# A change to a kernel

A Trainium2 kernel in raw Bass. Each change is traced through the code before it is run; then its result is given, and at the end why.

## The inputs

From the reference program:

~~~python
D_MODEL = 1024
BATCH = 1
SEQ = 256
DEPTH = 2
GRID_W = 64
N_HEADS = 8
KV_HEADS = 2
HEAD_DIM = 64
Q_PER_KV = N_HEADS // KV_HEADS
AXIS_DIM = HEAD_DIM // 2
ROPE_THETA = 10000.0
Q_BLOCK = 128
Q_DIM = N_HEADS * HEAD_DIM
KV_DIM = KV_HEADS * HEAD_DIM
CONV_CH = D_MODEL // 2
CONV_WIDTH = 31
IN_PROJ_DIM = Q_DIM + 2 * KV_DIM + 2 * CONV_CH
MIX_DIM = Q_DIM + CONV_CH
POOL_WINDOWS = (2, 4, 8, 16)
POOL_GROUPS = len(POOL_WINDOWS)
POOL_GC = D_MODEL // POOL_GROUPS
FFN_DIM = 2816
N_EXPERTS = 8
TOP_K = 2
EXPERT_DIM = 3584
PLE_DIM = 256
EPS = 1e-6
kernel_name = "hybrid_attn_conv_pool_moe_encoder"
_drawn_inputs = setup_inputs
def setup_inputs(seed: int = 0) -> dict:
    key = jax.random.key(seed)
    ks = iter(jax.random.split(key, 40))
    n_even = (DEPTH + 1) // 2
    n_odd = DEPTH // 2
    f32 = jnp.float32
    def nrm(shape, scale):
        return jax.random.normal(next(ks), shape, f32) * scale
    def gain(shape):
        return 1.0 + 0.05 * jax.random.normal(next(ks), shape, f32)
    return {
        "x": nrm((BATCH, SEQ, D_MODEL), 1.0),
        "p": nrm((DEPTH, BATCH, SEQ, PLE_DIM), 1.0),
        "norm_mix": gain((DEPTH, D_MODEL)),
        "norm_ffn": gain((DEPTH, D_MODEL)),
        "w_in": nrm((n_even, D_MODEL, IN_PROJ_DIM), D_MODEL ** -0.5),
        "q_norm": gain((n_even, HEAD_DIM)),
        "k_norm": gain((n_even, HEAD_DIM)),
        "conv_w": nrm((n_even, CONV_WIDTH, CONV_CH), CONV_WIDTH ** -0.5),
        "conv_b": nrm((n_even, CONV_CH), 0.02),
        "conv_ln_g": gain((n_even, CONV_CH)),
        "conv_ln_b": nrm((n_even, CONV_CH), 0.02),
        "w_out": nrm((n_even, MIX_DIM, D_MODEL), MIX_DIM ** -0.5),
        "ffn_wg": nrm((n_even, D_MODEL, FFN_DIM), D_MODEL ** -0.5),
        "ffn_wu": nrm((n_even, D_MODEL, FFN_DIM), D_MODEL ** -0.5),
        "ffn_wd": nrm((n_even, FFN_DIM, D_MODEL), FFN_DIM ** -0.5),
        "pool_w": nrm((n_odd, POOL_GROUPS, POOL_GC, POOL_GC), POOL_GC ** -0.5),
        "pool_scale": gain((n_odd, D_MODEL)),
        "router_w": nrm((n_odd, D_MODEL, N_EXPERTS), D_MODEL ** -0.5),
        "moe_wg": nrm((n_odd, N_EXPERTS, D_MODEL, EXPERT_DIM), D_MODEL ** -0.5),
        "moe_wu": nrm((n_odd, N_EXPERTS, D_MODEL, EXPERT_DIM), D_MODEL ** -0.5),
        "moe_wd": nrm((n_odd, N_EXPERTS, EXPERT_DIM, D_MODEL), EXPERT_DIM ** -0.5),
        "ple_norm": gain((DEPTH, D_MODEL)),
        "ple_gate_w": nrm((DEPTH, D_MODEL, D_MODEL), D_MODEL ** -0.5),
        "ple_proj": nrm((DEPTH, PLE_DIM, D_MODEL), PLE_DIM ** -0.5),
    }
def setup_inputs(seed=0):
    import zlib
    import numpy as np
    out = dict(_drawn_inputs(seed))
    spreads = {}
    factors = {'q_norm': 5.538, 'k_norm': 8.0, 'conv_b': 2.82, 'conv_ln_b': 3.522, 'ple_norm': 2.721}
    for name, (base, spread) in spreads.items():
        noise = np.random.default_rng([zlib.crc32(name.encode()), seed]).standard_normal(out[name].shape)
        drawn = base * np.exp(spread * noise) if base else spread * noise
        out[name] = __import__('jax').numpy.asarray(drawn.astype(out[name].dtype))
    for name, factor in factors.items():
        out[name] = (out[name] * factor).astype(out[name].dtype)
    return out
~~~

## The kernel

This version passes the check below. Parts that the changes do not touch are left out, as marked.

~~~python
import concourse.bass as bass
import numpy as np
from concourse import mybir
F32 = mybir.dt.float32
F32R = mybir.dt.float32r
I32 = mybir.dt.int32
U32 = mybir.dt.uint32
ALU = mybir.AluOpType
ACT = mybir.ActivationFunctionType
AX = mybir.AxisListType
P = 128
D = 1024
SEQ = 256
T = SEQ // P
KT = D // P
GRID_W = 64
HEADS, KV_HEADS, HEAD_DIM = 8, 2, 64
HALF = HEAD_DIM // 2
QK = (HEADS + KV_HEADS) * HEAD_DIM
CONV_CH, CONV_W = 512, 31
# ... lines 21 to 28 left out
ROWS = 4
PIECE = 1024
CHUNK = 4 * PIECE
RING = 7
AHEAD = 4
# ... lines 34 to 37 left out
C_IDENT, C_IOTA, C_MEAN, C_ONES, C_BEFORE, C_COS, C_SIN, C_TOKEN, C_ROW, C_END = 0, 128, 256, 384, 512, 640, 704, 768, 770, 778
# ... lines 39 to 61 left out
        if j >= 1:
            out.append(("moe_wd", j - 1))
    return out
# ... lines 65 to 70 stand in the diff
PE_TAPS = tuple((3, k) for k in range(CONV_W)) + tuple((2, k) for k in range(SHARED, CONV_W))
EARLY_TAPS = tuple((c, k) for k in range(EARLY_ROWS) for c in range(2))
LATE_PAIRS = tuple((c, k) for k in range(EARLY_ROWS, CONV_W) for c in range(2))
LATE_TAPS = sorted([((n + 0.5) / len(LATE_PAIRS), t) for n, t in enumerate(LATE_PAIRS)]
# ... lines 75 to 82 left out
ND, NX = len(DENSE), len(EXPERT)
GROUPS = EF // COLS
XP = 4 * NX
# ... lines 86 to 99 left out
    before = [m for m in range(n) if slot_of(m) == slot_of(n)]
    return FIRST[before[-1] + 1] if before else None
XSLOT = [slot_of(ND + i) for i in range(NX)]
XFILL = [sum(dmas_of(m) for m in range(1, ND) if slot_of(m) == XSLOT[i]) + 1 + sum(XSLOT[q] == XSLOT[i] for q in range(i))
         for i in range(NX)]
# ... lines 105 to 110 stand in the diff
def last_chunk(q):
    return max(i for i in range(NL) if LPIECE[i] <= q)
def kernel_program(nc, a, out):
    def sb(name, shape, dt=F32):
        return nc.alloc_sbuf_tensor(name, shape, dt)
    def sem(name):
        return nc.alloc_semaphore(name)
    ring = sb("ring", [P, RING, CHUNK])
    hi_ring = sb("hi_ring", [P, AHEAD, PIECE], F32R)
    lo_ring = sb("lo_ring", [P, AHEAD, PIECE], F32R)
    xT_hi = sb("xT_hi", [P, KT, SEQ], F32R)
    xT_lo = sb("xT_lo", [P, KT, SEQ], F32R)
    mT_hi = sb("mT_hi", [P, KT, SEQ], F32R)
    mT_lo = sb("mT_lo", [P, KT, SEQ], F32R)
    h = sb("h", [P, T, D])
    tok = sb("tok", [P, T, D])
    misc = sb("misc", [P, 2048])
    spread = sb("spread", [P, SEQ], F32R)
# ... lines 129 to 152 left out
    ident = cst[:, C_IDENT:C_IOTA]
# ... lines 154 to 198 left out
    pT_hi, pT_lo = p_views(mT_hi), p_views(mT_lo)
# ... lines 200 to 209 left out
    y_hi = [xT_hi[:, 4 * c:4 * c + 4, P:SEQ] for c in range(2)]
    y_lo = [xT_lo[:, 4 * c:4 * c + 4, P:SEQ] for c in range(2)]
    x_rows = nc.dram_tensor("x_rows", (SEQ, D), F32, kind="Internal").ap()
    y_rows = nc.dram_tensor("y_rows", (BLOCKS * P, D), F32, kind="Internal").ap()
    Y = nc.alloc_psum_tensor("Y", [P, 4, 512], F32)
    G = nc.alloc_psum_tensor("G", [P, 4, 512], F32)
    G8 = G[:, :, :].rearrange("p b (k n) -> p (b k) n", k=2)
    Y8 = Y[:, :, :].rearrange("p b (k n) -> p (b k) n", k=2)
    p_bank = [G8[:, 2:4, :], G8[:, 6:8, :]]
    xg_hi, xg_lo = xT_hi[:, :, 0:P], xT_lo[:, :, 0:P]
    xg_bank = (G[:, 3, :], Y[:, 2, :])
    aT_hi = mT_hi[:, :, 0:P].rearrange("p (b f) n -> p b f n", b=2)
    aT_lo = mT_lo[:, :, 0:P].rearrange("p (b f) n -> p b f n", b=2)
    slot_in = [sem(f"slot_in{i}") for i in range(RING)]
    hi_done, lo_done, pe_piece = sem("hi_done"), sem("lo_done"), sem("pe_piece")
    cst_in, vec_in, qk_gain_in = sem("cst_in"), sem("vec_in"), sem("qk_gain_in")
    first_in = [sem(f"first_in{s}") for s in range(4)]
# ... lines 227 to 233 stand in the diff
    qkv_copied, qk_ss, qk_std, qk_rot = sem("qkv_copied"), sem("qk_ss"), sem("qk_std"), sem("qk_rot")
    qk_tr, qk_tr_copied = sem("qk_tr"), sem("qk_tr_copied")
    sig_done, glu_done, pads_set = sem("sig_done"), sem("glu_done"), sem("pads_set")
# ... lines 237 to 246 left out
    ptok_tr, p_hi, p_lo, sig_gate, gated = sem("ptok_tr"), sem("p_hi"), sem("p_lo"), sem("sig_gate"), sem("gated")
    gate_add, half_sq, bias_set, band_scaled = sem("gate_add"), sem("half_sq"), sem("bias_set"), sem("band_scaled")
    pool_scaled, pooled = sem("pool_scaled"), sem("pooled")
    bank_done = sem("bank_done")
# ... lines 251 to 261 left out
    y_out, rows_made, pair_add = sem("y_out"), sem("rows_made"), sem("pair_add")
# ... lines 263 to 265 left out
    last_hi, last_lo, last_piece = sem("last_hi"), sem("last_lo"), sem("last_piece")
# ... lines 267 to 269 left out
    yhi_done, ylo_done, scat_mm = sem("yhi_done"), sem("ylo_done"), sem("scat_mm")
    chain_v = sem("chain_v")
    stored = sem("stored")
    w_in = a["w_in"][0].rearrange("(k p) n -> p k n", p=P)
    def dense_source(name, kind, j, pieces):
        if name == "w_in":
            c0, n = {"q": (0, 512), "kv": (512, 256)}[kind]
# ... lines 277 to 284 left out
        rows = m[j * ROWS * P:(j * ROWS + pieces) * P, :]
# ... lines 286 to 296 left out
    def _(sp):
        def load(n_slot, src, rows, width):
            dst = ring[:, n_slot, 0:rows * width].rearrange("p (r n) -> p r n", r=rows)
# ... lines 300 to 302 left out
        def load_ab(n, first, last, done):
            dst = ring[:, slot_of(n), :].rearrange("p (k h n) -> p k h n", k=KT, h=2)
            for half in range(2):
                at = 768 + half * CONV_CH + DENSE[n][2] * 256
# ... lines 307 to 321 left out
        def expert_loads(first, last, base):
            with sp.Fori(first, last) as it:
                for i, (name, j) in enumerate(EXPERT):
                    before = PB + 4 * (i - RING + 1) if i >= RING else FIRST[ND - RING + i + 1]
                    sp.wait_ge(lo_done, it * XP + before)
# ... lines 327 to 337 left out
        def last_load(i):
            src, rows, width = last_source(i)
            dst = ring[:, LSLOT[i], 0:rows * width].rearrange("p (r n) -> p r n", r=rows)
            sp.dma_start(dst, src).then_inc(last_in[LSLOT[i]] if i else slot_in[LSLOT[i]], 16)
        def last_head(done):
            for i in range(RING + 1):
                sp.wait_ge(lo_done, PB + done * XP + 4 * (i - RING + 1))
                last_load(i)
        expert_loads(0, MAIN, 0)
        sp.wait_ge(tabs_done, 1)
        n_most = sp.value_load(most[0:1, 0:1])
        with sp.If(n_most > P):
            expert_loads(MAIN, ITERS, MAIN)
            last_head(ITERS)
        with sp.Else():
            last_head(MAIN)
        for i in range(RING + 1, NL):
# ... lines 355 to 364 stand in the diff
        act.dma_start(vec[:, :], a["vectors"]).then_inc(vec_in, 16)
        def hi(n, chunk_sem=None, value=None, where=None):
            if chunk_sem is not None:
                act.wait_ge(chunk_sem, value)
            act.activation(hi_ring[:, n % AHEAD, :], where, ACT.Copy).then_inc(hi_done, 1)
        did = [0]
        def hi_upto(last):
            while did[0] <= min(last, PB - 1):
                n = did[0]
                c = max(m for m in range(ND) if FIRST[m] <= n)
                s = slot_of(c)
                if n >= AHEAD:
                    act.wait_ge(pe_piece, n - AHEAD + 1)
                if n >= PB - 2:
                    act.wait_ge(pool_scaled, 2 + 3 * (n - PB + 2))
                off = (n - FIRST[c]) * PIECE
                filled, value = (slot_in[s], 16 * fills_of(c)) if c else (first_in[n], 32)
                hi(n, filled, value, ring[:, s, off:off + PIECE])
                did[0] += 1
            for q in range(max(did[0] - PB, 0), last - PB + 1):
                act.wait_ge(pe_piece, PB + q - AHEAD + 1)
                hi(PB + q, slot_in[XSLOT[0]], 16 * XFILL[0], ring[:, XSLOT[0], q * PIECE:(q + 1) * PIECE])
                did[0] += 1
        def norm(i):
            act.activation(std[:, i, 0:1], eps[:, 0:1], ACT.Sqrt).then_inc(warm, 1)
            act.wait_ge(warm, i + 1)
            for t in range(T):
                act.wait_ge(h_ready, T * i + t + 1) if i else act.wait_ge(x_in[t], 16)
                act.activation(tok[:, t, :], h[:, t, :], ACT.Square, accum_out=ss[:, i, t:t + 1]).then_inc(ss_done, 1)
                act.wait_ge(ss_done, T * i + t + 1)
                act.activation(std[:, i, t:t + 1], ss[:, i, t:t + 1], ACT.Sqrt, bias=eps[:, 0:1], scale=1.0 / D).then_inc(std_done, 1)
        def norm_hi(i, bank=G8):
            for k in range(KT):
                act.wait_ge(tr_done, KT * i + (k | 1) + 1)
                act.activation(xT_hi[:, k, :], bank[:, k, :], ACT.Copy, scale=gains[:, i, k:k + 1]).then_inc(nhi_done, 1)
# ... lines 400 to 435 left out
        for u in range(2):
            half = slice(u * HEAD_DIM, (u + 1) * HEAD_DIM)
# ... lines 438 to 443 left out
        for i in range(HEADS + 2):
# ... lines 445 to 462 left out
            if i >= 3 and i % 2 == 1:
                c = (i - 3) // 2
                act.wait_ge(o_done, c + 1)
                act.activation(mT_hi[:, c, :], G[:, c % 2, 0:SEQ], ACT.Copy).then_inc(o_hi, 1)
        act.wait_ge(conv_mm, 1)
        act.activation(conv[:, 3, :], G[:, 3, 0:SEQ], ACT.Identity, bias=conv_b[:, 3:4]).then_inc(conv_out, 1)
        act.wait_ge(cent_done, 1)
        act.activation(ln_sq, conv, ACT.Square).then_inc(sq_done, 1)
        hi_upto(14 + AHEAD)
        act.wait_ge(var_mm, 1)
        act.activation(ln_std, G[:, 1, 0:SEQ], ACT.Sqrt, bias=eps[:, 0:1]).then_inc(lnstd_done, 1)
        act.wait_ge(lnn_done, 1)
        for c in range(CT + 1):
            if c < CT:
                act.activation(ln_out[:, c, :], conv[:, c, :], ACT.Silu, bias=ln_b[:, c:c + 1], scale=ln_g[:, c:c + 1]).then_inc(silu_c, 1)
            if c:
# ... lines 479 to 486 stand in the diff
        act.activation(factor_row, Y[:, 0, 0:SEQ], ACT.Copy).then_inc(factor_out, 1)
        def p_high(i):
            act.wait_ge(ptok_tr, i + 1)
            act.activation(pT_hi[i], p_bank[i].rearrange("p k (t n) -> p k t n", t=T), ACT.Copy).then_inc(p_hi, 1)
# ... lines 491 to 495 left out
        for n in range(6, ND):
# ... lines 497 to 507 left out
            if name == "ffn_wu":
                act.wait_ge(fmul, j + 1)
                b = 4 * (j % 2)
                act.activation(mT_hi[:, b:b + f, :], ffn_act[:, 0:f, :], ACT.Copy).then_inc(fhi, 1)
        def gate(gate_end):
            act.activation(unused[:, 0:1], eps[:, 0:1], ACT.Sigmoid)
            act.wait_ge(rstd_done, T * 3)
            for b in range(2 * T):
                t, c = b // 2, slice((b % 2) * 512, (b % 2 + 1) * 512)
                if b < 2 * T - 1:
                    act.wait_ge(bank_done, 3 * 2 + b + 1)
                else:
                    act.wait_ge(pe_piece, gate_end)
                act.activation(tok[:, t, c], Y[:, b, :], ACT.Sigmoid, scale=rstd[:, 2, t:t + 1]).then_inc(sig_gate, 1)
                if b == 2 * T - 1:
                    act.activation(std[:, 3, 0:1], eps[:, 0:1], ACT.Sqrt).then_inc(warm, 1)
                    act.wait_ge(warm, 4)
                    act.wait_ge(bias_set, 1)
                    act.activation(std[:, 3, 0:1], ss_half[:, 0, 1:2], ACT.Sqrt, bias=half_bias[:, 0:1], scale=1.0 / D).then_inc(std_done, 1)
                act.wait_ge(gate_add, b + 1)
                act.activation(tok[:, t, c], h[:, t, c], ACT.Square, accum_out=ss_half[:, t, b % 2:b % 2 + 1]).then_inc(half_sq, 1)
            act.wait_ge(half_sq, 2 * T)
            act.wait_ge(bias_set, 2)
            act.activation(std[:, 3, 1:2], ss_half[:, 1, 1:2], ACT.Sqrt, bias=half_bias[:, 1:2], scale=1.0 / D).then_inc(std_done, 1)
            act.sem_inc(ss_done, T)
        g0 = [n for n in range(ND) if DENSE[n][0] == "proj0"][0]
        norm_hi(2, Y8)
        for g, c0, c1, at in pool_scale:
# ... lines 536 to 589 left out
        def last(q):
# ... lines 591 to 596 left out
        def last_expert(done):
            for q in range(XP):
# ... lines 599 to 608 left out
                if name == "moe_wg" and s == 3:
# ... lines 610 to 613 left out
                    act.activation(x_act, G[:, 0, :], ACT.Silu).then_inc(last_silu, 1)
                if name == "moe_wu" and s == 3 and j == 3:
                    act.wait_ge(sp_mm, 1)
                    act.activation(spread[:, :], Y[:, 3, 0:SEQ], ACT.Copy).then_inc(sp_out, 1)
# ... lines 618 to 624 left out
            for q in range(XP + AHEAD + 1, LPIECE[NL]):
                last(q)
# ... lines 627 to 631 left out
        with act.Else():
            for half in range(2):
                gathered_hi(half, 2 * NE + 1 + half)
            experts(MAIN, ITERS, 1)
# ... lines 636 to 647 stand in the diff
        chain = [0]
        def link(ins):
            chain[0] += 1
            ins.then_inc(chain_v, 1)
            dve.wait_ge(chain_v, chain[0])
        def lo(n, where):
            dve.tensor_tensor(lo_ring[:, n % AHEAD, :], where, hi_ring[:, n % AHEAD, :].bitcast(F32),
                              ALU.subtract).then_inc(lo_done, 1)
        did = [0]
        def lo_upto(last):
# ... lines 658 to 670 left out
        def norm(i):
            for t in range(T):
                factor(i, t)
                dve.wait_ge(rstd_done, T * i + t + 1)
                dve.tensor_scalar(tok[:, t, :], h[:, t, :], rstd[:, i, t:t + 1], None, ALU.mult).then_inc(tok_done, 1)
        def norm_lo(i, bank=G8, first=0, last=KT):
            for k in range(first, last):
# ... lines 678 to 688 stand in the diff
        dve.sem_inc(h_ready, T)
        lo_upto(1)
        norm_lo(0, Y8)
        lo_upto(2 + AHEAD)
        def glu(half):
            c = slice(2 * half, 2 * half + 2)
            dve.wait_ge(sig_done, half + 1)
            dve.tensor_tensor(upad[:, c, PAD:PAD + SEQ], G8[:, c, :], sig_b, ALU.mult).then_inc(glu_done, 1)
            dve.wait_ge(glu_done, half + 1)
        def tap(c, k):
            if k == 0:
                dve.tensor_scalar(conv[:, c, :], upad[:, c, 0:SEQ], conv_w[:, c, 0:1], conv_b[:, c:c + 1],
                                  ALU.mult, ALU.add).then_inc(conv_v[c], 1)
            else:
                dve.wait_ge(conv_v[c], k)
                dve.scalar_tensor_tensor(out=conv[:, c, :], in0=upad[:, c, k:k + SEQ], scalar=conv_w[:, c, k:k + 1],
                                         in1=conv[:, c, :], op0=ALU.mult, op1=ALU.add).then_inc(conv_v[c], 1)
# ... lines 706 to 758 left out
        def o_low(c):
            dve.wait_ge(o_hi, c + 1)
            dve.tensor_tensor(mT_lo[:, c, :], G[:, c % 2, 0:SEQ], mT_hi[:, c, :].bitcast(F32), ALU.subtract).then_inc(o_lo, 1)
        nqk = qk_scale[:, 20:40].rearrange("p (t n) -> p n t", t=T)
        for i in range(HEADS + 2):
            if i < HEADS:
# ... lines 765 to 767 left out
                dve.tensor_tensor(s_small[:, 44 + 2 * b:46 + 2 * b], s_small[:, 40 + 2 * b:42 + 2 * b], nqk[:, i, :],
                                  ALU.mult).then_inc(neg_done, 1)
# ... lines 770 to 782 left out
        dve.tensor_tensor(conv[:, 2, :], conv[:, 2, :], G[:, 2, 0:SEQ], ALU.add).then_inc(conv_v[2], 1)
        dve.wait_ge(mean_mm, 1)
        dve.tensor_tensor(conv, conv, G[:, 0, 0:SEQ].unsqueeze(1).broadcast_to([P, CT, SEQ]), ALU.subtract).then_inc(cent_done, 1)
        lo_upto(14 + AHEAD)
        dve.wait_ge(lnstd_done, 1)
        link(dve.reciprocal(ln_rstd, ln_std))
        dve.tensor_tensor(conv, conv, ln_rstd.unsqueeze(1).broadcast_to([P, CT, SEQ]), ALU.mult).then_inc(lnn_done, 1)
        for c in range(CT):
            dve.wait_ge(c_hi, c + 1)
# ... lines 792 to 798 stand in the diff
            factor(1, t)
        dve.wait_ge(rstd_done, T * 2)
        for t in range(T):
            dve.tensor_scalar(factor_diag[:, t, :], ident, rstd[:, 1, t:t + 1], None, ALU.mult).then_inc(factor_d, 1)
        def p_low(i):
            dve.wait_ge(p_hi, i + 1)
            dve.tensor_tensor(pT_lo[i], p_bank[i].rearrange("p k (t n) -> p k t n", t=T), pT_hi[i].bitcast(F32),
                              ALU.subtract).then_inc(p_lo, 1)
        last_group = max(c[2] for c in DENSE if c[0] == "ffn_wg")
        for n in range(6, ND):
# ... lines 809 to 817 left out
            if name == "ffn_wg":
# ... lines 819 to 821 left out
                dve.wait_ge(pe_piece, FIRST[n + 1])
                dve.tensor_tensor(ffn_act[:, 0:pieces, :], G8[:, 0:pieces, :],
                                  factor_row.unsqueeze(1).broadcast_to([P, pieces, SEQ]), ALU.mult).then_inc(fscaled, 1)
            if name == "ffn_wu":
                b = 4 * (j % 2)
                dve.wait_ge(pe_piece, FIRST[n + 1])
                dve.wait_ge(fsilu, j + 1)
                dve.tensor_tensor(ffn_act[:, 0:pieces, :], ffn_act[:, 0:pieces, :], G8[:, 4:4 + pieces, :], ALU.mult).then_inc(fmul, 1)
                dve.wait_ge(fhi, j + 1)
                dve.tensor_tensor(mT_lo[:, b:b + pieces, :], ffn_act[:, 0:pieces, :], mT_hi[:, b:b + pieces, :].bitcast(F32),
                                  ALU.subtract).then_inc(flo, 1)
        g0 = [n for n in range(ND) if DENSE[n][0] == "proj0"][0]
        for t in range(T):
            dve.wait_ge(bank_done, 3 * 1 + 2) if t == 0 else dve.wait_ge(pe_piece, FIRST[g0])
# ... lines 836 to 849 stand in the diff
        norm_lo(2, Y8)
        lo_upto(FIRST[g0 + 1] - 1 + AHEAD)
# ... lines 852 to 855 left out
        for s in range(2):
            lo_upto(FIRST[g0 + 3] - 3 + s)
            for g, c0, c1, scale in pool_scale:
                if g // 2 == s:
# ... lines 860 to 866 stand in the diff
        for t in range(T):
            factor(3, t)
            dve.wait_ge(rstd_done, T * 3 + t + 1)
            dve.tensor_scalar(bands[:, t, :, :], bands[:, t, :, :], rstd[:, 3, t:t + 1], None, ALU.mult).then_inc(band_scaled, 1)
        lo_upto(PB - 2)
        norm_lo(3, G8, 0, KT // 2)
        lo_upto(PB - 1)
        norm_lo(3, G8, KT // 2, KT)
        dve.wait_ge(rw_hi_done, 1)
        dve.tensor_tensor(rw_lo[:, :, :], rw, rw_hi[:, :, :].bitcast(F32), ALU.subtract).then_inc(rw_lo_done, 1)
        for s in range(2):
            c = slice(s * 512, (s + 1) * 512)
            dve.wait_ge(pe_piece, PB - 1 + s)
            for t in range(T):
                dve.tensor_tensor(h[:, t, c], h[:, t, c], Y[:, 2 * t + s, :], ALU.add).then_inc(h_ready if s else pooled, 1)
# ... lines 882 to 896 left out
        last_gate = rt[:, 141:143]
# ... lines 898 to 931 left out
        link(dve.scalar_tensor_tensor(out=rank1, in0=ranks, scalar=-NOWHERE, in1=mask, op0=ALU.add, op1=ALU.mult))
# ... lines 933 to 989 left out
        def last(q):
# ... lines 991 to 999 left out
        def add_pair(c, t):
            dve.wait_ge(pair_in[t], 16 * (c + 1))
            if c:
                dve.wait_ge(pair_add, t + 1)
            dve.scalar_tensor_tensor(out=h[:, t, :], in0=tok[:, t, :], scalar=(p1, p2)[c][:, t:t + 1], in1=h[:, t, :],
                                     op0=ALU.mult, op1=ALU.add).then_inc(pair_add, 1)
        def last_expert():
            for q in range(XP):
# ... lines 1008 to 1015 left out
                if name == "moe_wu" and s == 3:
                    dve.wait_ge(last_piece, q + 1)
                    dve.wait_ge(last_silu, j + 1)
                    dve.tensor_tensor(x_act, x_act, G[:, 1, :], ALU.mult).then_inc(last_mul, 1)
                last(q + AHEAD)
                if name == "moe_wg" and s == 3 and j >= 1:
                    last_at_low(j - 1)
                if name == "moe_wu" and s == 0 and j == 1:
                    picks(slice(MAIN, NE), last_pick)
                if name == "moe_wd" and s == 0 and j == GROUPS - 2:
                    last_at_low(GROUPS - 1)
# ... lines 1027 to 1039 stand in the diff
                        factor(5, t)
                last(q)
        dve.wait_ge(tabs_done, 1)
# ... lines 1043 to 1046 left out
        with dve.Else():
            picks(slice(NE, NE + 1), pick_done)
            token_list(NE)
            for half in range(2):
# ... lines 1051 to 1057 stand in the diff
        pool.memset(upad[:, :, PAD + SEQ:], 0.0).then_inc(pads_set, 1)
        pool.memset(kT[:, :, :, :], 0.0).then_inc(k_zero, 1)
        pool.wait_ge(cst_in, 16)
        pool.wait_ge(qk_gain_in, 16)
        gain = qk_gain.rearrange("p (n c f) -> p n c f", c=2, f=HALF)
        for n in range(2):
            for m, (angle, c) in enumerate(((cos, 0), (sin, 1), (cos, 1), (sin, 0))):
                pool.tensor_tensor(table[:, :, n, m, :], angle[:, :, :],
                                   gain[:, n, c, :].unsqueeze(1).broadcast_to([P, T, HALF]), ALU.mult).then_inc(table_set, 1)
        pool.wait_ge(tabs_done, 1)
        pool.wait_ge(gain_in, 16)
        pool.wait_ge(h_ready, T * 5)
        pool.wait_ge(pooled, T)
        for t in range(T):
            pool.tensor_scalar(tok[:, t, :], h[:, t, :], rstd[:, 4, t:t + 1], None, ALU.mult).then_inc(row_scaled, 1)
        for t in range(T):
            pool.wait_ge(row_scaled, t + 1)
            pool.tensor_tensor(tok[:, t, :], tok[:, t, :], gain_row, ALU.mult).then_inc(x_scaled, 1)
        for t in range(T):
            pool.wait_ge(x_scaled, t + 1)
            pool.dma_start(x_rows[t * P:(t + 1) * P, :], tok[:, t, :]).then_inc(x_rows_in, 16)
# ... lines 1079 to 1119 left out
        def pairs(blocks):
            pool.wait_ge(y_rows_in, 16 * (blocks + 1))
            pool.wait_ge(rows_made, 1)
            for c in range(2):
                for t in range(T):
                    if c:
                        pool.wait_ge(pair_add, t + 1)
# ... lines 1127 to 1141 left out
    def _(pe):
        def piece(n, last):
            last.then_inc(pe_piece, 1)
        def three(dst, s_hi, s_lo, m_hi, m_lo, start, stop):
            pe.matmul(dst, s_hi, m_hi, start=start, stop=False, skip_group_check=True)
            pe.matmul(dst, s_lo, m_hi, start=False, stop=False, skip_group_check=True)
            return pe.matmul(dst, s_hi, m_lo, start=False, stop=stop, skip_group_check=True)
# ... lines 1149 to 1168 stand in the diff
                pe.wait_ge(lo_done, n0 + s + 1)
                w_hi, w_lo = piece_at(hi_ring, n0 + s, width), piece_at(lo_ring, n0 + s, width)
                for r in range(per):
                    k = s * per + r
                    for t in range(T):
                        ins = three(dst(t), xT_hi[:, k, t * P:(t + 1) * P], xT_lo[:, k, t * P:(t + 1) * P],
                                    w_hi[:, r, :], w_lo[:, r, :], k == 0, k == KT - 1)
                piece(n0 + s, ins)
            return ins
        def cols_channels(n0, pieces, bank0, width, i):
            per = PIECE // width
            tiles = width // P
            for s in range(pieces):
                pe.wait_ge(lo_done, n0 + s + 1)
                w_hi, w_lo = piece_at(hi_ring, n0 + s, width), piece_at(lo_ring, n0 + s, width)
                for r in range(per):
                    k = s * per + r
                    if bank0 == 0:
                        pe.wait_ge(nlo_done, KT * i + k + 1)
                    for f in range(tiles):
                        ins = three(G8[:, 2 * bank0 + f, :], w_hi[:, r, f * P:(f + 1) * P], w_lo[:, r, f * P:(f + 1) * P],
# ... lines 1190 to 1202 stand in the diff
            return ins
        def bank_rows(n, tiles):
            for b in range(2 * T):
                t, c = b // 2, b % 2
                for u, (s_hi, s_lo) in enumerate(tiles):
                    if b == 0:
                        pe.wait_ge(lo_done, n + u + 1)
                    w_hi, w_lo = hi_ring[:, (n + u) % AHEAD, :], lo_ring[:, (n + u) % AHEAD, :]
                    ins = three(Y[:, b, :], s_hi[:, t * P:(t + 1) * P], s_lo[:, t * P:(t + 1) * P],
                                w_hi[:, c * 512:(c + 1) * 512], w_lo[:, c * 512:(c + 1) * 512], False, u == len(tiles) - 1)
                    if b == 2 * T - 1:
# ... lines 1214 to 1219 stand in the diff
            for t in range(T):
                for u, (s_hi, s_lo) in enumerate(tiles):
                    w_hi, w_lo = hi_ring[:, (n + u) % AHEAD, :], lo_ring[:, (n + u) % AHEAD, :]
                    for c in range(2):
                        ins = three(bank[:, 2 * t + c, :], s_hi[:, t * P:(t + 1) * P], s_lo[:, t * P:(t + 1) * P],
                                    w_hi[:, c * 512:(c + 1) * 512], w_lo[:, c * 512:(c + 1) * 512], False, u == 1)
                        if u and (t, c) != (T - 1, 1):
                            ins.then_inc(bank_done, 1)
                    if t == T - 1:
                        piece(n + u, ins)
        pe.wait_ge(cst_in, 16)
        norm(0, Y8)
        def ab_channels(n0, half, pieces):
            for s in pieces:
                pe.wait_ge(lo_done, n0 + s + 1)
                w_hi, w_lo = piece_at(hi_ring, n0 + s, 512), piece_at(lo_ring, n0 + s, 512)
                for r in range(2):
                    k = 2 * s + r
                    if half == 0:
                        pe.wait_ge(nlo_done, k + 1)
# ... lines 1240 to 1274 left out
        for i in range(STEPS):
# ... lines 1276 to 1289 left out
            if i >= 2:
# ... lines 1291 to 1295 left out
                for k in range(T):
                    ins = pe.matmul(G[lo_p:lo_p + HEAD_DIM, (hd // 2) % 2, 0:SEQ],
# ... lines 1298 to 1304 left out
        pe.wait_ge(conv_v[2], SHARED + 1)
        pe.wait_ge(conv_out, 1)
# ... lines 1307 to 1324 stand in the diff
                for t in range(T):
                    ins = pe.transpose(p_bank[i][:, k, t * P:(t + 1) * P], p_tok[i][t][:, k * P:(k + 1) * P], ident)
            ins.then_inc(ptok_tr, 1)
        last_group = max(c[2] for c in DENSE if c[0] == "ffn_wg")
        norm(1, Y8)
        for n in range(6, ND):
# ... lines 1331 to 1344 left out
            if name == "ffn_wd":
# ... lines 1346 to 1350 left out
                if j == last_group:
                    b = 4 * (j % 2)
                    last_rows(FIRST[n], [(mT_hi[:, b + f, :], mT_lo[:, b + f, :]) for f in range(2)], Y)
                    continue
                for f in range(pieces):
                    b = 4 * (j % 2) + f
                    rows(FIRST[n] + f, mT_hi[:, b, :], mT_lo[:, b, :], Y, j == 0 and f == 0, False)
        def ple(first):
            pe.wait_ge(p_lo, 2)
# ... lines 1360 to 1368 stand in the diff
        unread(Y[:, 0, :], 10)
        for t in range(T):
            pe.wait_ge(band_scaled, t + 1)
            for k in range(KT):
                ins = pe.matmul(G8[:, k, t * (SEQ - BAND):t * (SEQ - BAND) + BAND], h[:, t, k * P:(k + 1) * P], bands[:, t, k // 2, :],
                                start=(t == 0 and k % 2 == 0), stop=(t == T - 1), skip_group_check=True)
                if t == T - 1:
                    ins.then_inc(tr_done, 1)
        for s in range(2):
            n = FIRST[ND - 1] + s
            pe.wait_ge(lo_done, n + 1)
            w_hi, w_lo = piece_at(hi_ring, n, 256), piece_at(lo_ring, n, 256)
            for r in range(4):
                g, k = 2 * s + r // 2, 4 * s + r
                pe.wait_ge(nlo_done, KT * 3 + k + 1)
# ... lines 1384 to 1389 left out
        pe.wait_ge(h_ready, T * 5)
        for k in range(KT):
            pe.wait_ge(nlo_done, KT * 4 + k + 1)
# ... lines 1393 to 1424 left out
        def up_piece(bank, slot, s):
            w_hi, w_lo = piece_at(hi_ring, slot, 512), piece_at(lo_ring, slot, 512)
# ... lines 1427 to 1441 left out
        def experts(first, last, extra):
            with pe.Fori(first, last) as it:
# ... lines 1444 to 1448 left out
                for i, (name, j) in enumerate(EXPERT):
                    if name == "moe_wd":
                        for f in range(4):
# ... lines 1452 to 1456 left out
                            pe.wait_ge(lo_done, it * XP + (n + 1))
# ... lines 1458 to 1461 left out
                    bank, free = (0, xsilu) if name == "moe_wg" else (1, xmul)
                    if j:
                        pe.wait_ge(free, it * GROUPS + j)
                    for s in range(4):
                        n = PB + 4 * i + s
                        pe.wait_ge(lo_done, it * XP + (n + 1))
# ... lines 1468 to 1476 left out
        def last_head(done, gathered):
            for s in range(4):
                pe.wait_ge(lo_done, PB + done * XP + s + 1)
                if s % 2 == 0:
                    pe.wait_ge(xlo_done, 2 * gathered - 1 + s // 2)
                up_piece(0, PB + s, s).then_inc(last_piece, 1)
        def last_transposes(j):
            pe.wait_ge(last_mul, j + 1)
# ... lines 1485 to 1498 stand in the diff
                    continue
                bank, free = (0, last_silu) if name == "moe_wg" else (1, last_mul)
                if name != "moe_wd" and j:
                    pe.wait_ge(free, j)
                for s in range(4):
# ... lines 1504 to 1508 left out
                    if q >= AHEAD:
                        pe.wait_ge(last_lo, q - AHEAD + 1)
                    ins = down_piece(q, j, s) if name == "moe_wd" else up_piece(bank, q, s)
                    ins.then_inc(last_piece, 1)
# ... lines 1513 to 1516 left out
                elif name == "moe_wu" and j == 2:
                    pe.wait_ge(last_pick, 1)
                    for t in range(T):
                        ins = pe.transpose(Y[:, 3, t * P:(t + 1) * P], pick[:, t, :], ident)
                    ins.then_inc(sp_mm, 1)
# ... lines 1522 to 1552 stand in the diff
            last_head(MAIN, MAIN + 1)
            last_expert(MAIN)
        with pe.Else():
# ... lines 1556 to 1614 left out
~~~

## The check

Each version is built for the chip and then run in the instruction-level simulator with its race detector on. The run must end, and the outputs must be finite and agree with the reference within bounds. A version can fail by a data race, a semaphore race, a deadlock, NaN or inf, wrong values, a read of memory that it has not written, or a refusal by the build. The simulator fills memory that was never written with NaN and refuses most reads of bytes that still belong to an earlier tile.

## Change 1, to the kernel above

~~~diff
--- before.py
+++ after.py
@@ -65,6 +65,7 @@
 DENSE = dense_chunks()
 EXPERT = expert_chunks()
 RAW = (1, 2, 4, 5)
+HALVED = (1, 5)
 SCALED = (0, 3)
 SHARED = 26
 EARLY_ROWS = 16
@@ -105,6 +106,7 @@
 PER = NX // RING
 LAST = [(name, j, 4) for name, j in EXPERT] + [("proj1", 0, 2), ("gate1", 0, 4), ("gate1", 1, 4)]
 NL = len(LAST)
+LAST_PARTS = ((0, 0, 512), (1, 0, 512), (2, 0, 512), (3, 0, 256), (3, 256, 512))
 LPIECE = [sum(c[2] for c in LAST[:i]) for i in range(NL + 1)]
 LSLOT = [XSLOT[i % NX] for i in range(NL)]
 LFILL = [sum(LSLOT[q] == LSLOT[i] for q in range(1, i + 1)) for i in range(NL)]
@@ -227,7 +229,7 @@
     p_in, band_in, scale_in = sem("p_in"), sem("band_in"), sem("scale_in")
     x_in = [sem(f"x_in{t}") for t in range(T)]
     eps_set = sem("eps_set")
-    h_ready = sem("h_ready")
+    h_ready, half_ready = sem("h_ready"), sem("half_ready")
     warm = sem("warm")
     ss_done, std_done, rstd_done, tok_done = sem("ss_done"), sem("std_done"), sem("rstd_done"), sem("tok_done")
     tr_done, nhi_done, nlo_done = sem("tr_done"), sem("nhi_done"), sem("nlo_done")
@@ -355,10 +357,10 @@
             sp.wait_ge(last_lo, 4 * (i - RING + 1) - AHEAD)
             last_load(i)
         out_rows = out[0].rearrange("(t p) d -> p t d", p=P)
-        for t, c0, c1, n in ((0, 0, D, 2), (1, 0, 512, 3), (1, 512, D, 4)):
+        for t, c0, c1, n in ((0, 0, D, 2), (1, 0, 512, 3), (1, 512, 768, 4), (1, 768, D, 5)):
             sp.wait_ge(gated, n)
             sp.dma_start(out_rows[:, t, c0:c1], h[:, t, c0:c1]).then_inc(stored, 16)
-        sp.wait_ge(stored, 16 * 3)
+        sp.wait_ge(stored, 16 * 4)
     @block.scalar
     def _(act):
         act.dma_start(cst[:, :], a["consts"]).then_inc(cst_in, 16)
@@ -479,8 +481,9 @@
                 act.wait_ge(silu_c, c)
                 act.activation(mT_hi[:, 3 + c, :], ln_out[:, c - 1, :], ACT.Copy).then_inc(c_hi, 1)
                 hi_upto(13 + c + AHEAD)
+        hi_upto(20 + AHEAD)
+        norm_hi(1, Y8)
         hi_upto(21 + AHEAD)
-        norm_hi(1, Y8)
         norm(1)
         hi_upto(FIRST[7] - 1 + AHEAD)
         act.wait_ge(factor_mm, 1)
@@ -636,12 +639,12 @@
             last_expert(ITERS)
         act.activation(unused[:, 1:2], eps[:, 0:1], ACT.Sigmoid)
         act.wait_ge(rstd_done, T * 6)
-        for b in range(2 * T):
-            if b < 2 * T - 1:
-                act.wait_ge(bank_done, 3 * 3 + b + 1)
+        for n, (b, c0, c1) in enumerate(LAST_PARTS):
+            if n < len(LAST_PARTS) - 1:
+                act.wait_ge(bank_done, 3 * 3 + n + 1)
             else:
                 act.wait_ge(last_piece, LPIECE[NL])
-            act.activation(tok[:, b // 2, (b % 2) * 512:(b % 2 + 1) * 512], Y[:, b, :], ACT.Sigmoid,
+            act.activation(tok[:, b // 2, (b % 2) * 512 + c0:(b % 2) * 512 + c1], Y[:, b, c0:c1], ACT.Sigmoid,
                            scale=rstd[:, 5, b // 2:b // 2 + 1]).then_inc(sig_gate, 1)
     @block.vector
     def _(dve):
@@ -678,11 +681,13 @@
                 dve.wait_ge(nhi_done, KT * i + (k | 1) + 1)
                 dve.scalar_tensor_tensor(out=xT_lo[:, k, :], in0=bank[:, k, :], scalar=gains[:, i, k:k + 1],
                                          in1=xT_hi[:, k, :].bitcast(F32), op0=ALU.mult, op1=ALU.subtract).then_inc(nlo_done, 1)
-        def add_rows(i, use, end):
-            for t in range(T):
-                dve.wait_ge(bank_done, 3 * use + 2) if t == 0 else dve.wait_ge(pe_piece, end)
-                dve.tensor_tensor(h[:, t, :], h[:, t, :], Y[:, 2 * t:2 * t + 2, :].rearrange("p b n -> p (b n)"),
-                                  ALU.add).then_inc(h_ready, 1)
+        def add_halves(i, use, end):
+            for c in range(2):
+                for t in range(T):
+                    b = 2 * c + t
+                    dve.wait_ge(bank_done, 3 * use + b + 1) if b < 3 else dve.wait_ge(pe_piece, end)
+                    dve.tensor_tensor(h[:, t, c * 512:(c + 1) * 512], h[:, t, c * 512:(c + 1) * 512], Y[:, b, :],
+                                      ALU.add).then_inc(h_ready if c else half_ready, 1)
             dve.wait_ge(h_ready, T * (i + 1))
         dve.memset(eps[:, :], EPS).then_inc(eps_set, 1)
         norm(0)
@@ -792,7 +797,7 @@
             dve.tensor_tensor(mT_lo[:, 4 + c, :], ln_out[:, c, :], mT_hi[:, 4 + c, :].bitcast(F32), ALU.subtract).then_inc(c_lo, 1)
             lo_upto(14 + c + AHEAD)
         lo_upto(19 + AHEAD)
-        add_rows(1, 0, 22)
+        add_halves(1, 0, 22)
         norm_lo(1, Y8)
         lo_upto(21 + AHEAD)
         for t in range(T):
@@ -836,14 +841,13 @@
             dve.scalar_tensor_tensor(out=h[:, t, :], in0=Y[:, 2 * t:2 * t + 2, :].rearrange("p b n -> p (b n)"),
                                      scalar=rstd[:, 1, t:t + 1], in1=h[:, t, :], op0=ALU.mult, op1=ALU.add).then_inc(h_ready, 1)
         dve.wait_ge(h_ready, T * 3)
-        def gate(i):
+        def gate():
             for b in range(2 * T):
                 t, c = b // 2, slice((b % 2) * 512, (b % 2 + 1) * 512)
-                dve.wait_ge(sig_gate, 2 * T * i + b + 1)
+                dve.wait_ge(sig_gate, b + 1)
                 link(dve.tensor_tensor(tok[:, t, c], tok[:, t, c], G[:, b, :], ALU.mult))
-                ins = dve.tensor_tensor(h[:, t, c], h[:, t, c], tok[:, t, c], ALU.add)
-                ins.then_inc(gated if i else gate_add, 1)
-                if i == 0 and b % 2:
+                dve.tensor_tensor(h[:, t, c], h[:, t, c], tok[:, t, c], ALU.add).then_inc(gate_add, 1)
+                if b % 2:
                     dve.wait_ge(half_sq, b)
                     dve.tensor_scalar(half_bias[:, t:t + 1], ss_half[:, t, 0:1], 1.0 / D, EPS, ALU.mult, ALU.add).then_inc(bias_set, 1)
         lo_upto(FIRST[g0] - 1 + AHEAD)
@@ -860,7 +864,7 @@
                     at = ring[:, slot_of(ND - 1), g * 512:(g + 1) * 512].rearrange("p (k n) -> p k n", k=2)[:, :, c0:c1]
                     dve.tensor_tensor(at, at, scale.unsqueeze(1).broadcast_to([P, 2, c1 - c0]), ALU.mult).then_inc(pool_scaled, 1)
         lo_upto(FIRST[g0 + 3] - 1)
-        gate(0)
+        gate()
         dve.wait_ge(gate_add, 2 * T)
         dve.sem_inc(h_ready, T)
         dve.wait_ge(band_in, 16)
@@ -1027,13 +1031,15 @@
                 if name == "moe_wd" and s == 1 and 2 <= j < 2 + 2 * T:
                     add_pair((j - 2) // T, j % T)
             last(XP - 1 + AHEAD)
-            for t in range(T):
-                dve.wait_ge(scat_mm, t + 1)
-                dve.wait_ge(pair_add, T + t + 1)
-                dve.scalar_tensor_tensor(out=h[:, t, :], in0=Y[:, 2 * t:2 * t + 2, :].rearrange("p b n -> p (b n)"),
-                                         scalar=last_gate[:, t:t + 1], in1=h[:, t, :], op0=ALU.mult, op1=ALU.add).then_inc(h_ready, 1)
+            for c in range(2):
+                for t in range(T):
+                    part = h[:, t, c * 512:(c + 1) * 512]
+                    dve.wait_ge(scat_mm, 2 * c + t + 1)
+                    dve.wait_ge(pair_add, T + t + 1)
+                    dve.scalar_tensor_tensor(out=part, in0=Y[:, 2 * c + t, :], scalar=last_gate[:, t:t + 1], in1=part,
+                                             op0=ALU.mult, op1=ALU.add).then_inc(h_ready if c else half_ready, 1)
+            norm_lo(5, Y8)
             last(XP + AHEAD)
-            norm_lo(5, Y8)
             for q in range(XP + AHEAD + 1, LPIECE[NL]):
                 if q == XP + AHEAD + 2:
                     for t in range(T):
@@ -1051,7 +1057,11 @@
                 gathered_lo(half, 2 * NE + 1 + half)
             experts(MAIN, ITERS, 1)
             last_expert()
-        gate(1)
+        for n, (b, c0, c1) in enumerate(LAST_PARTS):
+            t, c = b // 2, slice((b % 2) * 512 + c0, (b % 2) * 512 + c1)
+            dve.wait_ge(sig_gate, 2 * T + n + 1)
+            link(dve.tensor_tensor(tok[:, t, c], tok[:, t, c], G[:, b, c0:c1], ALU.mult))
+            dve.tensor_tensor(h[:, t, c], h[:, t, c], tok[:, t, c], ALU.add).then_inc(gated, 1)
     @block.gpsimd
     def _(pool):
         pool.memset(upad[:, :, 0:PAD], 0.0)
@@ -1149,20 +1159,27 @@
         def unread(bank, count):
             for _ in range(count):
                 pe.matmul(bank, xT_hi[:, 0, 0:P], xT_hi[:, 0:2, :], start=True, stop=True)
+        def norm_half(i, bank, half):
+            src = h if i in RAW else tok
+            for t in range(T):
+                if i not in HALVED and i not in RAW:
+                    pe.wait_ge(tok_done, T * SCALED.index(i) + t + 1)
+                elif half or i not in HALVED + (4,):
+                    pe.wait_ge(h_ready, T * i + t + 1)
+                elif i == 4:
+                    pe.wait_ge(pooled, t + 1)
+                for k in range(half * KT // 2, (half + 1) * KT // 2):
+                    if i in HALVED:
+                        if half == 0 and t == 0 and k % 2 == 0:
+                            pe.wait_ge(half_ready, T * HALVED.index(i) + k // 2 + 1)
+                        if half and t == 0 and k == KT - 2:
+                            pe.wait_ge(h_ready, T * (i + 1))
+                    ins = pe.transpose(bank[:, k, t * P:(t + 1) * P], src[:, t, k * P:(k + 1) * P], ident)
+                    if t == T - 1:
+                        ins.then_inc(tr_done, 1)
         def norm(i, bank=G8):
-            src = h if i in RAW else tok
             for half in range(2):
-                for t in range(T):
-                    if i == 4 and half == 0:
-                        pe.wait_ge(pooled, t + 1)
-                    elif i in RAW:
-                        pe.wait_ge(h_ready, T * i + t + 1)
-                    else:
-                        pe.wait_ge(tok_done, T * SCALED.index(i) + t + 1)
-                    for k in range(half * KT // 2, (half + 1) * KT // 2):
-                        ins = pe.transpose(bank[:, k, t * P:(t + 1) * P], src[:, t, k * P:(k + 1) * P], ident)
-                        if t == T - 1:
-                            ins.then_inc(tr_done, 1)
+                norm_half(i, bank, half)
         def cols_tokens(n0, pieces, dst, width):
             per = PIECE // width
             for s in range(pieces):
@@ -1190,13 +1207,15 @@
                                     xT_hi[:, k, :], xT_lo[:, k, :], k == 0 and f % 2 == 0, k == KT - 1)
                 piece(n0 + s, ins)
             return ins
-        def rows(n, s_hi, s_lo, bank, first, last):
+        def rows(n, s_hi, s_lo, bank, first, last, freed=None):
             pe.wait_ge(lo_done, n + 1)
             w_hi, w_lo = hi_ring[:, n % AHEAD, :], lo_ring[:, n % AHEAD, :]
             if len(s_hi.shape) == 2:
                 s_hi, s_lo = (s.rearrange("p (t n) -> p t n", t=T) for s in (s_hi, s_lo))
             for t in range(T):
                 for c in range(2):
+                    if freed is not None:
+                        pe.wait_ge(nlo_done, freed + 2 * (2 * t + c + 1))
                     ins = three(bank[:, 2 * t + c, :], s_hi[:, t, :], s_lo[:, t, :],
                                 w_hi[:, c * 512:(c + 1) * 512], w_lo[:, c * 512:(c + 1) * 512], first, last)
             piece(n, ins)
@@ -1214,6 +1233,27 @@
                         piece(n + u, ins)
                 if b < 2 * T - 1:
                     ins.then_inc(bank_done, 1)
+        def out_rows(n, e, first):
+            pe.wait_ge(lo_done, n + 1)
+            w_hi, w_lo = hi_ring[:, n % AHEAD, :], lo_ring[:, n % AHEAD, :]
+            for c in range(2):
+                for t in range(T):
+                    ins = three(Y[:, 2 * c + t, :], mT_hi[:, e, t * P:(t + 1) * P], mT_lo[:, e, t * P:(t + 1) * P],
+                                w_hi[:, c * 512:(c + 1) * 512], w_lo[:, c * 512:(c + 1) * 512], first, False)
+            piece(n, ins)
+        def last_out_rows(n, e):
+            for u in range(2):
+                pe.wait_ge(lo_done, n + u + 1)
+            for c in range(2):
+                for t in range(T):
+                    for u in range(2):
+                        w_hi, w_lo = hi_ring[:, (n + u) % AHEAD, :], lo_ring[:, (n + u) % AHEAD, :]
+                        ins = three(Y[:, 2 * c + t, :], mT_hi[:, e + u, t * P:(t + 1) * P], mT_lo[:, e + u, t * P:(t + 1) * P],
+                                    w_hi[:, c * 512:(c + 1) * 512], w_lo[:, c * 512:(c + 1) * 512], False, u == 1)
+                        if (c, t) == (1, T - 1):
+                            piece(n + u, ins)
+                    if (c, t) != (1, T - 1):
+                        ins.then_inc(bank_done, 1)
         def last_rows(n, tiles, bank):
             for u in range(2):
                 pe.wait_ge(lo_done, n + u + 1)
@@ -1307,18 +1347,18 @@
         for c in range(CT):
             ins = pe.matmul(G[:, 0, 0:SEQ], mean_mat, conv[:, c, :], start=(c == 0), stop=(c == CT - 1))
         ins.then_inc(mean_mm, 1)
-        rows(14, mT_hi[:, 0, :], mT_lo[:, 0, :], Y, True, False)
+        out_rows(14, 0, True)
         pe.wait_ge(sq_done, 1)
         for c in range(CT):
             ins = pe.matmul(G[:, 1, 0:SEQ], mean_mat, ln_sq[:, c, :], start=(c == 0), stop=(c == CT - 1))
         ins.then_inc(var_mm, 1)
         for e in range(1, 4):
-            rows(14 + e, mT_hi[:, e, :], mT_lo[:, e, :], Y, False, False)
+            out_rows(14 + e, e, False)
         for e in range(4, 6):
             pe.wait_ge(c_lo, e - 3)
-            rows(14 + e, mT_hi[:, e, :], mT_lo[:, e, :], Y, False, False)
+            out_rows(14 + e, e, False)
         pe.wait_ge(c_lo, 4)
-        last_rows(20, [(mT_hi[:, e, :], mT_lo[:, e, :]) for e in (6, 7)], Y)
+        last_out_rows(20, 6)
         def p_transposes(i):
             pe.wait_ge(p_in, 16 * 2 * T)
             for k in range(2):
@@ -1360,9 +1400,8 @@
             rows(first, pT_hi[0][:, 0], pT_lo[0][:, 0], G, True, False)
             norm(2, Y8)
             rows(first + 1, pT_hi[0][:, 1], pT_lo[0][:, 1], G, False, True)
-            pe.wait_ge(nlo_done, KT * 3)
             for k in range(KT - 4):
-                rows(first + 2 + k, xT_hi[:, k, :], xT_lo[:, k, :], Y, k == 0, False)
+                rows(first + 2 + k, xT_hi[:, k, :], xT_lo[:, k, :], Y, k == 0, False, None if k else KT * 2)
             bank_rows(first + KT - 2, [(xT_hi[:, k, :], xT_lo[:, k, :]) for k in range(KT - 4, KT)])
         ple(FIRST[[n for n in range(ND) if DENSE[n][0] == "proj0"][0]])
         pe.wait_ge(sig_gate, 2)
@@ -1485,14 +1524,17 @@
             if j:
                 pe.wait_ge(last_at_lo, j)
             act_transposes().then_inc(last_at_mm, 1)
-        def last_rows_of(q, s_hi, s_lo, bank, first, last):
+        def last_rows_of(q, s_hi, s_lo, bank, first, last, tokens=range(T), freed=None):
             pe.wait_ge(last_lo, q - AHEAD + 1)
             w_hi, w_lo = hi_ring[:, q % AHEAD, :], lo_ring[:, q % AHEAD, :]
-            for t in range(T):
+            for t in tokens:
                 for c in range(2):
+                    if freed is not None:
+                        pe.wait_ge(nlo_done, freed + 2 * (2 * t + c + 1))
                     ins = three(bank[:, 2 * t + c, :], s_hi[:, t, :], s_lo[:, t, :],
                                 w_hi[:, c * 512:(c + 1) * 512], w_lo[:, c * 512:(c + 1) * 512], first, last)
-            ins.then_inc(last_piece, 1)
+                if t == T - 1:
+                    ins.then_inc(last_piece, 1)
         def last_expert(done):
             for i, (name, j) in enumerate(EXPERT):
                 if i == 0:
@@ -1522,31 +1564,30 @@
             last_rows_of(XP, pT_hi[1][:, 0], pT_lo[1][:, 0], G, True, False)
             pe.wait_ge(sp_out, 1)
             pe.wait_ge(ylo_done, 2)
+            for c in range(2):
+                for t in range(T):
+                    dst = Y[:, 2 * c + t, :]
+                    pe.matmul(dst, spread[:, t * P:(t + 1) * P], y_hi[c], start=True, stop=False)
+                    pe.matmul(dst, spread[:, t * P:(t + 1) * P], y_lo[c], start=False, stop=True).then_inc(scat_mm, 1)
             for t in range(T):
-                for c in range(2):
-                    dst = Y[:, 2 * t + c, :]
-                    pe.matmul(dst, spread[:, t * P:(t + 1) * P], y_hi[c], start=True, stop=False)
-                    ins = pe.matmul(dst, spread[:, t * P:(t + 1) * P], y_lo[c], start=False, stop=True)
-                ins.then_inc(scat_mm, 1)
-            norm(5, Y8)
-            last_rows_of(XP + 1, pT_hi[1][:, 1], pT_lo[1][:, 1], G, False, True)
-            pe.wait_ge(nlo_done, KT * 6)
-            for k in range(KT - 2):
+                norm_half(5, Y8, t)
+                last_rows_of(XP + 1, pT_hi[1][:, 1], pT_lo[1][:, 1], G, False, True, (t,))
+            for k in range(KT - 3):
                 last_rows_of(XP + 2 + k, xT_hi[:, k, :].rearrange("p (t n) -> p t n", t=T),
-                             xT_lo[:, k, :].rearrange("p (t n) -> p t n", t=T), Y, k == 0, False)
-            for u in range(2):
-                pe.wait_ge(last_lo, XP + KT + u - AHEAD + 1)
-            for t in range(T):
-                for u in range(2):
-                    q, k = XP + KT + u, KT - 2 + u
-                    w_hi, w_lo = hi_ring[:, q % AHEAD, :], lo_ring[:, q % AHEAD, :]
-                    for c in range(2):
-                        ins = three(Y[:, 2 * t + c, :], xT_hi[:, k, t * P:(t + 1) * P], xT_lo[:, k, t * P:(t + 1) * P],
-                                    w_hi[:, c * 512:(c + 1) * 512], w_lo[:, c * 512:(c + 1) * 512], False, u == 1)
-                        if u and (t, c) != (T - 1, 1):
-                            ins.then_inc(bank_done, 1)
-                    if t == T - 1:
+                             xT_lo[:, k, :].rearrange("p (t n) -> p t n", t=T), Y, k == 0, False, freed=None if k else KT * 5)
+            for u in range(3):
+                pe.wait_ge(last_lo, XP + KT - 1 + u - AHEAD + 1)
+            for b, c0, c1 in LAST_PARTS:
+                t, at = b // 2, (b % 2) * 512
+                for u in range(3):
+                    q, k = XP + KT - 1 + u, KT - 3 + u
+                    w_hi, w_lo = hi_ring[:, q % AHEAD, at + c0:at + c1], lo_ring[:, q % AHEAD, at + c0:at + c1]
+                    ins = three(Y[:, b, c0:c1], xT_hi[:, k, t * P:(t + 1) * P], xT_lo[:, k, t * P:(t + 1) * P],
+                                w_hi, w_lo, False, u == 2)
+                    if (b, c1) == (2 * T - 1, 512):
                         ins.then_inc(last_piece, 1)
+                if (b, c1) != (2 * T - 1, 512):
+                    ins.then_inc(bank_done, 1)
         n_most = pe.value_load(most[0:1, 0:1])
         experts(0, MAIN, 0)
         with pe.If(n_most <= P):
~~~

### Trace

1. The diff, hunk by hunk.
- Constants: `HALVED = (1, 5)`; `LAST_PARTS`, five parts, with Y bank 3 in two 256-column parts.
- Semaphore `half_ready`.
- SP: four stores on `gated` 2, 3, 4, 5; final wait on `stored` 64.
- ACT: `norm_hi(1, Y8)` moves between `hi_upto(20 + AHEAD)` and `hi_upto(21 + AHEAD)`; the last sigmoids follow `LAST_PARTS`.
- DVE: `add_halves` replaces `add_rows`, bank `2 * c + t`; `gate()` serves layer 0 only; the last add runs by column half; `norm_lo(5, Y8)` goes before `last(XP + AHEAD)`; the final gate follows `LAST_PARTS`.
- PE: `norm_half`; `rows(..., freed)`; `out_rows` and `last_out_rows`; `last_rows_of` with `tokens` and `freed`; scatter into bank `2 * c + t`; three final pieces run by part.

2. Layer 0 output projection. `out_rows` and `last_out_rows` both write `Y[:, 2 * c + t, :]` with weight columns of half c and tokens of tile t. `add_halves` reads `Y[:, b, :]`, b = 2c+t, into `h[:, t, c * 512:(c + 1) * 512]`. The layouts agree. `bank_done` rises at (0,0), (0,1), (1,0) to 1, 2, 3, and the reader waits for 1, 2, 3, then `pe_piece` 22. Pieces 20 and 21 are both counted at (1,1), giving 22. The total of 3 leaves later offsets `3 * 1`, `3 * 2`, `3 * 3` intact.

3. Can norm 1 overwrite a Y bank before it is read? For half 0, t=0: k=0 waits `half_ready` 1 and writes bank 0 (`Y8` pairs k=2b, 2b+1 in bank b). k=2 waits 2 and writes bank 1. At t=1, h tile 1's first half is complete by the same 2. For half 1, t=0 waits `h_ready` 3 (bank 2 read), k=6 waits 4 (bank 3 read). Each bank is freed before its write. `tr_done` is raised on the t=1 transpose, and `norm_hi` waits for `(k | 1) + 1`, so ACT opens a bank only after both its slices are complete.

4. Do the counters of the other norms survive? i=0 waits `tok_done` as before; i=2 reaches the `h_ready` branch; i=4 waits `pooled` in half 0 and `h_ready` in half 1. `h_ready` gains 2 per norm: 2, 4, 6, 8, 10, 12. `half_ready` gains 2 in layer 0 and 2 at the end; i=5 waits 3 and 4 through `T * HALVED.index(i)`. These match.

5. ACT's `norm(1)` waits only `h_ready` 3 yet reads all of `h[:, 0, :]`, whose first half signals `half_ready`. The Trainium skill states that VectorE's queue is strict FIFO and that a held or dependent reader needs a semaphore on completion. The first-half write of tile 0 is two DVE instructions before the one that raises `h_ready` to 3; PE also needs it through `half_ready` directly. The suspicion rests on pipeline completion order, and the third increment is raised by a write issued later on that same FIFO. No printed line reverses them.

6. Could the ACT move deadlock? Piece 24 needs `pe_piece` 21, piece 25 needs 22; both arrive at the end of `last_out_rows`, which waits `lo_done` 22. DVE has already run `lo_upto(23)`. `norm_hi(1)` needs transposes, which need DVE's adds, which need only PE. DVE's piece 24 follows `norm_lo(1)`, whose hi piece ACT made before `norm_hi`. No cycle.

7. `ple` with `freed = KT * 2`: b=0 waits `nlo_done` 18, b=3 waits 24. Norm 2 raises it from 16 to 24, and 16+2(b+1) means bank b was fully read and `xT` slice 0 is ready. Later k come after the wait for 24. Closed.

8. The final scatter. PE writes Y0..Y3 with `scat_mm` 1..4; DVE waits `2 * c + t + 1` and reads bank 2c+t. `pair_add` 3 or 4 covers h and tok. `y_hi[c]` aliases `xT_hi`, which `norm_hi(5)` overwrites; its first `tr_done` comes from transposes issued after every scatter matmul, and the Trainium skill has MATMULs starting and completing in program order. Closed.

9. The interleave of piece XP+1. PE runs `norm_half(5, Y8, 0)`, tokens (0,), `norm_half(5, Y8, 1)`, tokens (1,). It waits `last_lo` XP-2; DVE's `last(XP + 3)` was before the scatter add and had brought it to XP. `norm_lo(5)` needs ACT; the ACT lines around norm 5 are left out, but ACT's piece XP+4 needs only piece XP, which precedes the scatter. `last_piece` is incremented once, at t=1. `freed = KT * 5` gives 42, 44, 46, 48: matching banks 0..3.

10. Piece arithmetic: k=0..4 use XP+2..XP+6; u=0..2 use XP+7..XP+9 with k=5..7. `LPIECE[NL]` is XP+10. Waiting for XP+9 needs ring slot XP+5, already consumed. All three increments fall on the last part, so `last_piece` reaches XP+10. No deadlock.

11. The final parts. n=0..2 are whole banks 0, 1, 2: ACT reads bank n while PE writes bank n+1. For n=3, PE finishes `Y[:, 3, 0:256]` and runs `ins.then_inc(bank_done, 1)`, raising it to 13. ACT waits `bank_done, 3 * 3 + n + 1` = 13 and reads `Y[:, 3, 0:256]`. Meanwhile PE's fifth trip issues nine matmuls into `Y[:, 3, 256:512]`. Is there a wait between these? The loop `for b, c0, c1 in LAST_PARTS` has no wait inside; the three `last_lo` waits stand before it. Nothing makes PE wait for that sigmoid, and ACT waits for `last_piece` only at n=4.

12. Do disjoint columns save it? One bank is 512 fp32, so columns 0..255 and 256..511 of `Y[:, 3]` are one bank, and both accesses span all four quadrants. The Trainium skill's PSUM page says that two engines on one bank and quadrant at once raise `PSUM_COLLISION`, also where a TensorE write and a ScalarE read touch disjoint columns. The two are released by the same completion, so they overlap unless ACT is late enough to miss all nine matmuls.

13. Remaining: final DVE gate waits `sig_gate` 5..9 after layer 0's four; it reads G, whose last write precedes the final loop on PE. Stores: `gated` 2 covers tile 0, 3 covers 0:512 of tile 1, 4 covers 512:768, 5 the rest. Four DMAs give 64. Values agree.

14. Weighing: the counts, layouts and waits close everywhere except at bank 3 of Y in the last gate. There ACT's read of the first half and PE's accumulation into the second are unordered in one bank. Everything else in the diff frees banks whole. The forecast is a PSUM bank conflict between PE and ACT; the remaining doubt is whether accesses to disjoint columns are counted by the detector.

Verdict before the run: it fails with a data race (chance of passing: 30 in 100).

### Result

The version failed with a data race.

~~~text
PsumBankConflict: PSUM bank conflict (core 0): Activation READ(Y) and the earlier PE WRITE(Y) both use PSUM bank 3, partitions 0-31, and nothing orders them: the earlier instruction is PE instruction #6619 and engine Activation is only synchronized with PE instructions through #6610.
Prior Instruction I-9118 :  PE Matmult out=[dt.float32@Y_set+1792:[[2048, 128], [1, 256]]] in=[dt.float32r@lo_ring_set+1792:[[4096, 128], [1, 256]], dt.float32r@xT_hi_set+1920:[[2048, 128], [1, 128]]] start_tensor_calc=False stop_tensor_calc=True tile_size=(128, 128) tile_position=(0, 0)  update:S[last_piece]++1
Current Instruction I-2563 : ACT Activation wait:S[bank_done]>=13 out=[dt.float32@tok_set+1536:[[2048, 128], [1, 256]]] in=[dt.float32@Y_set+1536:[[2048, 128], [1, 256]], 0, dt.float32@rstd_set+11:[[12, 128], [1, 1]], 0] func=ActivationFunctionType.Sigmoid  update:S[sig_gate]++1
~~~

## Trying a fix

Steps 11 and 12 found this: `I-9118`, PE #6619, is the last of nine matmuls into `Y[:, 3, 256:512]`; ACT `I-2563`, released by `bank_done` 13, knows PE only through #6610. PE must wait for that sigmoid, `sig_gate` 8.

~~~diff
--- before.py
+++ after.py
@@ -1579,4 +1579,6 @@
                 pe.wait_ge(last_lo, XP + KT - 1 + u - AHEAD + 1)
             for b, c0, c1 in LAST_PARTS:
+                if c0:
+                    pe.wait_ge(sig_gate, 2 * T + len(LAST_PARTS) - 1)
                 t, at = b // 2, (b % 2) * 512
                 for u in range(3):
~~~

Layer 0 leaves `sig_gate` at 4 and the first four final parts bring it to 8, so PE enters bank 3 again only after the read. The ninth increment follows `last_piece`, hence follows this wait. The new risk is a cycle: the fourth sigmoid needs `bank_done` 13 and `rstd_done` 12, neither of which should need the fifth part. Left-out ACT and DVE lines and a fault hidden until now keep some doubt. Chance of passing: 90 in 100.

The patched version passed the check.

The run confirms that the order from the fourth sigmoid to PE's fifth part is enough, and that the new wait makes no cycle, which the forecast had left open over left-out lines; the patched version was not run on a chip. It cures the fault and keeps all five parts and four stores. It gives up the overlap of that sigmoid with the matmuls into `Y[:, 3, 256:512]`. The printed lines show no second place to mend.

## Why change 1 failed

The rule that decides is on the Trainium skill's PSUM page: two engines collide by bank × quadrant, so disjoint columns of one bank do not separate them. Before the change one sigmoid read the whole of bank 3, and only after `last_piece` had reached `LPIECE[NL]`.

A chip would be exposed too: an overlapping TensorE write and ScalarE read raise `PSUM_COLLISION`, and the reader mostly gets wrong data. How often the two would overlap here is not run.

The trace in hindsight. The forecast was right. Steps 11 and 12 decided it, and both hold.

Recounted against the code: `pe_piece` 21 and 22, `nlo_done` 18 to 24 and 42 to 48, `last_lo` XP-2 and XP, `LPIECE[NL]` = XP+10, `sig_gate` 5 to 9, `stored` 64. One attribution in step 5 is loose: the Trainium skill asks for a semaphore for a dependent reader, while a held Vector instruction by its VectorE page starts only when every earlier Vector instruction has finished; the forecast does not rest on this. In step 12, "released by the same completion" is true of the sigmoid alone: no wait holds the fifth part's matmuls, which simply follow in PE's program order. The finding stands without that phrase.

The result settles step 14's doubt, whether disjoint columns of one bank are counted. Step 9 rested partly on left-out ACT lines around norm 5. The patched version keeps every line of the change and adds one wait, so step 5's `h_ready` ordering and step 9's interleave passed the simulator; on a chip they are not run.

To carry over. When a change splits a PSUM bank into column parts so that a reader can start early, check that no access by another engine to the other columns of that bank, in the same quadrants, is unordered with the read; hand over whole banks or put a wait between the two accesses, since disjoint columns in the same quadrants still collide.
